# A change to a kernel

A Trainium2 kernel in Tile. Each change is traced through the code before it is run; then its result is given, and at the end why.

## The inputs

From the reference program:

~~~python
D_MODEL = 1024
BATCH = 1
SEQ = 2048
DEPTH = 1
CTX_LEN = 256
GRID_W = 64
MIX_WIDTH = 2 * D_MODEL
CONV_WIDTH = MIX_WIDTH // 2
SSM_WIDTH = MIX_WIDTH - CONV_WIDTH
CONV_TAPS = 31
CONV_PAD = CONV_TAPS // 2
SSM_GROUP = 16
SSM_GROUPS = SSM_WIDTH // SSM_GROUP
SSM_STATE = 64
DT_MIN = 1e-3
DT_MAX = 1e-1
EPS = 1e-6
IN_COLS = 3 * CONV_WIDTH + 2 * SSM_WIDTH
SPLITS = (CONV_WIDTH, 2 * CONV_WIDTH, 3 * CONV_WIDTH, 3 * CONV_WIDTH + SSM_WIDTH)
U_START = 3 * CONV_WIDTH
kernel_name = 'hybrid_conformer_s5_prefix_dit_layer'
_first_inputs = setup_inputs
_narrow_inputs = setup_inputs
~~~

The reference program's inputs, by name, type and shape:

~~~text
x: float32 [1, 2048, 1024]
c: float32 [1, 1024]
ctx: float32 [1, 256, 1024]
c_ctx: float32 [1024]
norm_g: float32 [1, 1024]
w_ada: float32 [1, 1024, 3072]
b_ada: float32 [1, 3072]
w_in: float32 [1, 1024, 5120]
conv_dw: float32 [1, 31, 1024]
conv_db: float32 [1, 1024]
conv_ln_g: float32 [1, 1024]
conv_ln_b: float32 [1, 1024]
ssm_a_re: float32 [1, 2, 64, 64]
ssm_a_im: float32 [1, 2, 64, 64]
ssm_log_dt: float32 [1, 2, 64]
ssm_b_re: float32 [1, 2, 64, 64, 16]
ssm_b_im: float32 [1, 2, 64, 64, 16]
ssm_c_re: float32 [1, 2, 64, 16, 64]
ssm_c_im: float32 [1, 2, 64, 16, 64]
ssm_d: float32 [1, 1024]
ssm_glu_w: float32 [1, 1024, 1024]
ssm_glu_b: float32 [1, 1024]
w_out: float32 [1, 2048, 1024]
final_g: float32 [1024]
~~~

## The kernel

This version passes the check below. Parts that the changes do not touch are left out, as marked.

~~~python
import math
from contextlib import ExitStack
import concourse.bass as bass
import concourse.tile as tile
from concourse import mybir
F32 = mybir.dt.float32
F32R = mybir.dt.float32r
I32 = mybir.dt.int32
AF = mybir.ActivationFunctionType
ALU = mybir.AluOpType
MUL, ADD, SUB = ALU.mult, ALU.add, ALU.subtract
P = 128
D = 1024
SEQ = 2048
CTX = 256
T = 8
NC_ = SEQ // T
NX = CTX // T
NCOL = NC_ + NX
KT = D // P
NB = SEQ // 512
GR = 64
GH = 16
TAPS = 31
PAD = TAPS // 2
GRIDW = 64
ROWS = SEQ // GRIDW
EPS = 1e-6
TOE_PRIO = -600
MAGIC = 12582912.0
TWO_PI = 2.0 * math.pi
S_C, S_NG, S_BA, S_DW, S_DB, S_LG, S_LB, S_GB, S_D = 0, 16, 24, 48, 296, 304, 312, 320, 328
S_W = 344
C_ID, C_INV, C_POS, C_MASK, C_HPI, C_32, C_MAG = 0, 128, 256, 544, 560, 561, 562
C_W = 564
def _rsqrt(nc, pool, v, n, tag):
    it = pool.tile([P, n], I32, tag=f"{tag}i", name=f"{tag}i")
    y = pool.tile([P, n], I32, tag=f"{tag}y", name=f"{tag}y")
    p = pool.tile([P, n], F32, tag=f"{tag}p", name=f"{tag}p")
    nc.vector.tensor_scalar(it, v.bitcast(I32), 1, None, op0=ALU.logical_shift_right)
    nc.vector.tensor_scalar(y, it, -1.0, 1597463007.0, op0=MUL, op1=ADD)
    yf = y.bitcast(F32)
    for _ in range(3):
        nc.vector.scalar_tensor_tensor(p, yf, -0.5, yf, op0=MUL, op1=MUL)
        nc.vector.tensor_tensor(p, p, v, op=MUL)
        nc.vector.scalar_tensor_tensor(yf, p, 1.5, yf, op0=ADD, op1=MUL)
    return yf
class K:
    pass
def build(ctx: ExitStack, tc: tile.TileContext, ins: dict, out: bass.AP):
    nc = tc.nc
    DR = bass.MemoryType.DRAM
    PS = bass.MemoryType.PSUM
    const = ctx.enter_context(tc.tile_pool(name="const", bufs=1))
    dram = ctx.enter_context(tc.tile_pool(name="dram", bufs=1, space=DR))
    wp = ctx.enter_context(tc.tile_pool(name="wp", bufs=2))
    stage = ctx.enter_context(tc.tile_pool(name="stage", bufs=3))
    mm = ctx.enter_context(tc.tile_pool(name="mm", bufs=3, space=PS))
    u_d = [dram.tile([P, SEQ], F32, name=f"u_d{i}") for i in range(KT)]
    uc_d = [dram.tile([P, CTX], F32, name=f"uc_d{i}") for i in range(KT)]
    y_d = [dram.tile([P, SEQ], F32, name=f"y_d{i}") for i in range(KT)]
    sg_d = [dram.tile([P, SEQ], F32, name=f"sg_d{i}") for i in range(KT)]
    cg_d = [dram.tile([P, SEQ], F32, name=f"cg_d{i}") for i in range(KT)]
    cv_d = [dram.tile([P, SEQ], F32, name=f"cv_d{i}") for i in range(KT)]
    toe_d = [dram.tile([P, 240], F32, name=f"toe_d{i}") for i in range(GR // 4)]
    f_d = [dram.tile([P, 2, 4, P], F32, name=f"f_d{i}") for i in range(GR // 4)]
    gate_d = dram.tile([1, D], F32, name="gate_d")
    mix_d = [dram.tile([4, P, 16, P], F32, name=f"mix_d{i}") for i in range(NB)]
    cst = const.tile([P, C_W], F32, name="cst")
    nc.sync.dma_start(cst, ins["consts"])
    sml = const.tile([P, S_W], F32, name="sml")
    nc.sync.dma_start(sml, ins["smalls"])
    ident = cst[:, C_ID:C_ID + P]
    inv = cst[:, C_INV:C_INV + P]
    pos = cst[:, C_POS:C_POS + NCOL]
    mask = cst[:, C_MASK:C_MASK + GH]
    hpi = cst[:, C_HPI:C_HPI + 1]
    lre = const.tile([P, GR, T], F32, name="lre")
    lim = const.tile([P, GR, T], F32, name="lim")
    mag8 = const.tile([P, GR], F32, name="mag8")
    frq = const.tile([P, GR], F32, name="frq")
    frh = const.tile([P, GR], F32, name="frh")
    frl = const.tile([P, GR], F32, name="frl")
    kbr = const.tile([P, GR], F32, name="kbr")
    kbi = const.tile([P, GR], F32, name="kbi")
    ada = const.tile([P, 16, 2], F32, name="ada")
    ga = const.tile([P, KT, 2], F32, name="ga")
    vt, st = nc.vector.tensor_tensor, nc.vector.scalar_tensor_tensor
    vs = nc.vector.tensor_scalar
    act = nc.scalar.activation
    pt = nc.gpsimd.tensor_tensor
    last = [None]
    def mm3(ps, wh, wl, rh, rl, first, end):
        i = nc.tensor.matmul(ps, wh, rh, start=first, stop=False)
        if first and last[0] is not None:
            tc.add_manual_dep(i.ins, last[0].ins.name, mybir.DependencyInfo(
                mybir.DependencyClass.NoSync, mybir.DependencyReason.DATA), reason="order")
        nc.tensor.matmul(ps, wh, rl, start=False, stop=False)
        last[0] = nc.tensor.matmul(ps, wl, rh, start=False, stop=end)
    hh, xraw = {}, {}
    vstack, tstack, xstack, hstack, pstack = (ExitStack() for _ in range(5))
    vp = vstack.enter_context(tc.tile_pool(name="vp", bufs=2))
    tp = tstack.enter_context(tc.tile_pool(name="toe", bufs=1))
    xbp = xstack.enter_context(tc.tile_pool(name="xb", bufs=8))
    hpool = {}
    for nb in (0, 1):
        hpool[nb] = hstack.enter_context(tc.tile_pool(name=f"h{nb}", bufs=1, side="right"))
    nps = pstack.enter_context(tc.tile_pool(name="nps", bufs=1, space=PS))
    order = [None]
    def inorder(i):
        if order[0] is not None:
            tc.add_manual_dep(i.ins, order[0].ins.name, mybir.DependencyInfo(
                mybir.DependencyClass.NoSync, mybir.DependencyReason.DATA), reason="order")
        order[0] = i
    def load_x(pool, nb):
        for k in range(KT):
            xt = pool.tile([P, 512], F32, tag="x", name="xt")
            inorder(nc.sync.dma_start(xt, ins["x_t"][k * P:(k + 1) * P, nb * 512:(nb + 1) * 512]))
            xraw[k, nb] = xt
    def rms(tag, xts, n):
        nt = n // P
        ss = nps.tile([P, n], F32, tag="ss", name="ss")
        for k in range(KT):
            sq = stage.tile([P, n], F32, tag="sa", name="sq")
            act(sq, xts[k], AF.Square)
            q = k % 4
            nc.tensor.matmul(ss[32 * q:32 * q + 32], inv[:, 0:32], sq, start=(k < 4), stop=(k >= 4),
                             skip_group_check=True)
        sc = stage.tile([P, n], F32, tag="sa", name="ssc")
        act(sc, ss, AF.Copy)
        tm = nps.tile([P, nt], F32, tag="misc", name="sst")
        for i in range(nt):
            nc.tensor.matmul(tm[:, i:i + 1], sc[:, i * P:(i + 1) * P], cst[:, C_32:C_32 + 1], start=True, stop=True)
        v = const.tile([P, nt], F32, tag="nv" + tag, name="nv")
        vs(v, tm, EPS, None, op0=ADD)
        rs = _rsqrt(nc, const, v, nt, "nr" + tag)
        rb = nps.tile([P, n], F32, tag="rb", name="rb")
        for i in range(nt):
            dg = stage.tile([P, P], F32, tag="sa", name="dg")
            vs(dg, ident, rs[:, i:i + 1], float(D), op0=MUL, op1=MUL)
            nc.tensor.matmul(rb[:, i * P:(i + 1) * P], inv, dg, start=True, stop=True)
        return rb
    def modulate(xts, rb, n, which, part_of):
        for k in range(KT):
            hi, lo = part_of(k)
            sh_ = ada[:, k, which:which + 1]
            st(xts[k], xts[k], ga[:, k, which:which + 1], rb, op0=MUL, op1=MUL)
            act(hi, xts[k], AF.Identity, bias=sh_)
            st(lo, xts[k], sh_, hi.bitcast(F32), op0=ADD, op1=SUB)
    def xs_of(nb):
        return [xraw[k, nb] for k in range(KT)]
    def part_of(nb):
        def f(k):
            hh[k, nb] = (hpool[nb].tile([P, 512], F32R, tag=f"hi{k}", name="hi"),
                         hpool[nb].tile([P, 512], F32R, tag=f"lo{k}", name="lo"))
            return hh[k, nb]
        return f
    def weights(src, pool=wp, tag=""):
        raw = wp.tile([P, KT, P], F32, tag="wraw", bufs=1, name="wraw")
        nc.sync.dma_start(raw, src)
        return split(raw, pool, tag)
    def split(raw, pool=wp, tag=""):
        hi = pool.tile([P, KT, P], F32R, tag=f"whi{tag}", name="whi")
        lo = pool.tile([P, KT, P], F32R, tag=f"wlo{tag}", name="wlo")
        act(hi, raw, AF.Copy)
        pt(lo, raw, hi.bitcast(F32), op=SUB)
        return hi, lo
    def project(w, rhs, nb):
        ps = mm.tile([P, 512], F32, tag="mm", name="ps")
        for k in range(KT):
            rh, rl = rhs[k, nb]
            mm3(ps, w[0][:, k], w[1][:, k], rh, rl, k == 0, k == KT - 1)
        return ps
    def w_in(ct):
        return weights(ins["w_in"][ct])
    late = K()
    def conv(ct):
        v = vp.tile([P, SEQ], F32, tag="v", name="v")
        row = ct < KT // 2
        if row:
            vq = v.rearrange("p (e c a) -> p a e c", e=2, a=T // 2)
            half = [v.rearrange("p (e r m) -> p e r m", e=2, m=GRIDW // 2)[:, e] for e in range(2)]
        else:
            vq = v.rearrange("p (c a e) -> p a e c", e=2, a=T // 2)
            half = [v.rearrange("p (m e w) -> p e m w", e=2, w=GRIDW)[:, e] for e in range(2)]
        w, w2 = w_in(8 + ct), w_in(ct)
        for nb in range(NB):
            ps = project(w, hh, nb)
            act(vq[:, nb], ps.rearrange("p (j c) -> p j c", j=2), AF.Sigmoid)
            ps = project(w2, hh, nb)
            vt(vq[:, nb], ps.rearrange("p (j c) -> p j c", j=2), vq[:, nb], op=MUL)
            yield
        kw = sml[:, S_DW + TAPS * ct:S_DW + TAPS * (ct + 1)]
        M = GRIDW // 2 if row else ROWS // 2
        shp = [P, ROWS, M] if row else [P, M, GRIDW]
        q_shp = [P, ROWS, M + 1] if row else [P, M + 1, GRIDW]
        def at(t_, lo, hi):
            return t_[:, :, lo:hi] if row else t_[:, lo:hi, :]
        S_ = late.fir.tile(shp, F32, tag="S", name="fS")
        p_ = late.fir.tile(shp, F32, tag="P", name="fP")
        q_ = late.fir.tile(q_shp, F32, tag="Q", name="fQ")
        r_ = late.fir.tile(shp, F32, tag="R", name="fR")
        vt(S_, half[0], half[1], op=ADD)
        tap = (lambda j: kw[:, 2 * j + 15:2 * j + 16], lambda j: kw[:, 2 * j + 14:2 * j + 15],
               lambda j: comb[:, ct, j + 7:j + 8])
        nc.gpsimd.memset(at(q_, 0, 1), 0.0)
        for n, (acc, src, js, o) in enumerate(((p_, half[0], range(-7, 8), 0), (q_, half[1], range(-7, 9), 1),
                                               (r_, S_, range(-7, 9), 0))):
            if n == 1:
                act(at(acc, 1, M + 1), src, AF.Copy, scale=tap[n](0))
            else:
                act(acc, src, AF.Identity, scale=tap[n](0), bias=db[:, n // 2, ct:ct + 1])
            for j in sorted(js, key=abs)[1:]:
                lo_, hi_ = max(-o, -j), min(M, M - j)
                st(at(acc, lo_ + o, hi_ + o), at(src, lo_ + j, hi_ + j), tap[n](j), at(acc, lo_ + o, hi_ + o),
                   op0=MUL, op1=ADD)
        if row:
            y = [v.rearrange("p (a e r b) -> p e r b a", a=T // 2, e=2, r=ROWS)[:, e] for e in range(2)]
            tk = [t_.rearrange("p r (b a) -> p r b a", a=T // 2) for t_ in (p_, r_)]
            qk = [q_[:, :, i:i + M].rearrange("p r (b a) -> p r b a", a=T // 2) for i in range(2)]
        else:
            y = [v.rearrange("p (j m e b) -> p e m b j", j=T, m=M, e=2)[:, e] for e in range(2)]
            tk = [t_.rearrange("p m (b j) -> p m b j", j=T) for t_ in (p_, r_)]
            qk = [q_[:, i:i + M, :].rearrange("p m (b j) -> p m b j", j=T) for i in range(2)]
        vt(y[0], tk[0], qk[0], op=ADD)
        vt(p_, p_, at(q_, 1, M + 1), op=ADD)
        vt(y[1], tk[1], tk[0], op=SUB)
        nc.sync.dma_start(cv_d[ct], v)
        yield
    def scan_in(ct):
        w = w_in(24 + ct)
        for nb in range(NB):
            ps = project(w, hh, nb)
            us = stage.tile([P, 512], F32, tag="sa", name="us")
            act(us.rearrange("p (j c) -> p j c", j=2)[:, ::-1], ps.rearrange("p (j c) -> p j c", j=2), AF.Copy)
            nc.sync.dma_start(u_d[ct][:, (NB - 1 - nb) * 512:(NB - nb) * 512], us)
    def scan_in_ctx(ct, w):
        ps = mm.tile([P, CTX], F32, tag="mm", name="psc")
        for k in range(KT):
            mm3(ps, w[0][:, k], w[1][:, k], late.hch[:, k], late.hcl[:, k], k == 0, k == KT - 1)
        us = stage.tile([P, CTX], F32, tag="sa", name="usc")
        act(us.rearrange("p (j c) -> p j c", j=T)[:, ::-1], ps.rearrange("p (j c) -> p j c", j=T), AF.Copy)
        nc.sync.dma_start(uc_d[ct], us)
    gates = [(16 + ct, cg_d[ct]) for ct in range(KT)] + [(32 + ct, sg_d[ct]) for ct in range(KT)]
    def gate_tile(w, dst, nbs):
        for nb in nbs:
            ps = project(w, hh, nb)
            gs = stage.tile([P, 512], F32, tag="sa", name="gs")
            act(gs, ps, AF.Silu)
            nc.sync.dma_start(dst[:, nb * 512:(nb + 1) * 512], gs)
    with tc.tile_pool(name="wa", bufs=5, side="right") as wap, \
            tc.tile_pool(name="st", bufs=1, side="right") as sp, \
            tc.tile_pool(name="xa", bufs=16, side="right") as xap:
        are = sp.tile([P, GR], F32, name="are")
        aim = sp.tile([P, GR], F32, name="aim")
        ldt = sp.tile([P, GR], F32, name="ldt")
# ... lines 257 to 261 left out
        for i in range(4):
            cr = xbp.tile([P, 2, CTX], F32, tag="x", name="cr")
# ... lines 264 to 266 left out
        for k in range(KT):
            for h in range(2):
                wa = wap.tile([P, 1024], F32, tag="wa", name="wa")
# ... lines 270 to 273 left out
        for ct in range(KT):
            wa = wap.tile([P, KT, P], F32, tag="wa", name="wuc")
# ... lines 276 to 281 left out
        sil = sp.tile([P, KT, 32], F32, name="sil")
# ... lines 283 to 285 left out
        def sm(dt=F32, tag=None):
            cnt[0] += 1
            return sp.tile([P, GR], dt, tag=tag or f"sm{cnt[0]}", name=f"sm{cnt[0]}")
# ... lines 289 to 307 left out
        st(dt_, q, 1.0, s1, op0=ADD, op1=MUL)
        vt(dt_, dt_, s2, op=MUL)
        xr, phi = sm(), sm()
        vt(xr, are, dt_, op=MUL)
        vt(phi, aim, dt_, op=MUL)
        q, s1, s2 = exp_parts(xr)
        mag, em1 = sm(), sm()
        st(mag, q, 1.0, s1, op0=ADD, op1=MUL)
        vt(mag, mag, s2, op=MUL)
        vt(em1, q, s1, op=MUL)
        vt(em1, em1, s2, op=MUL)
        t0 = sm()
        vt(t0, s1, s2, op=MUL)
        vs(t0, t0, 1.0, None, op0=SUB)
        vt(em1, em1, t0, op=ADD)
        vt(t0, mag, mag, op=MUL)
        vt(t0, t0, t0, op=MUL)
        vt(mag8, t0, t0, op=MUL)
        n, ra, r = sm(), sm(), sm()
        vs(n, phi, 1.0 / TWO_PI, MAGIC, op0=MUL, op1=ADD)
        vs(n, n, MAGIC, None, op0=SUB)
# ... lines 329 to 341 left out
        vt(lr1, em1, cs, op=MUL)
        vt(sh, sh, sh, op=MUL)
        st(lr1, sh, -2.0, lr1, op0=MUL, op1=ADD)
        vs(lr, lr1, 1.0, None, op0=ADD)
        vt(li, mag, sn, op=MUL)
        f8, rh = sm(), sm()
        IH = 1.2734375
        IL = T / TWO_PI - IH
        vs(rh, ra, MAGIC / 512.0, MAGIC / 512.0, op0=ADD, op1=SUB)
        vt(ra, ra, rh, op=SUB)
        vs(f8, rh, IH, None, op0=MUL)
        vs(t0, f8, MAGIC, MAGIC, op0=ADD, op1=SUB)
        vt(f8, f8, t0, op=SUB)
        vs(t0, rh, IL, None, op0=MUL)
        st(t0, ra, IH + IL, t0, op0=MUL, op1=ADD)
        st(t0, n, -C3 * T / TWO_PI, t0, op0=MUL, op1=ADD)
        vt(f8, f8, t0, op=ADD)
        vs(t0, f8, MAGIC, MAGIC, op0=ADD, op1=SUB)
        vt(f8, f8, t0, op=SUB)
        nc.vector.tensor_copy(frq, f8)
        vs(frh, f8, 768.0, 768.0, op0=ADD, op1=SUB)
        vt(frl, f8, frh, op=SUB)
# ... lines 364 to 368 left out
        br = tp.tile([P, GR], F32, name="br")
        bi = tp.tile([P, GR], F32, name="bi")
        vt(den, are, are, op=MUL)
        vt(t0, aim, aim, op=MUL)
        vt(den, den, t0, op=ADD)
        nc.vector.reciprocal(den, den)
        vt(br, lr1, are, op=MUL)
        vt(t0, li, aim, op=MUL)
        vt(br, br, t0, op=ADD)
        vt(br, br, den, op=MUL)
        vt(bi, li, are, op=MUL)
        vt(t0, lr1, aim, op=MUL)
        vt(bi, bi, t0, op=SUB)
        vt(bi, bi, den, op=MUL)
        kr, ki = sm(), sm()
        vt(kr, lr, c8, op=MUL)
        vt(t0, li, s8, op=MUL)
        vt(kr, kr, t0, op=ADD)
        vt(ki, li, c8, op=MUL)
        vt(t0, lr, s8, op=MUL)
        vt(ki, ki, t0, op=SUB)
        vt(kbr, kr, br, op=MUL)
        vt(t0, ki, bi, op=MUL)
        vt(kbr, kbr, t0, op=SUB)
        vt(kbi, kr, bi, op=MUL)
        vt(t0, ki, br, op=MUL)
        vt(kbi, kbi, t0, op=ADD)
        pw = [tp.tile([P, GR, T], F32, tag="ff", bufs=2, name="pw") for i in range(2)]
        tw = sp.tile([P, GR, 4], F32, name="tw")
# ... lines 398 to 419 left out
        db = const.tile([P, 2, KT], F32, name="db")
        comb = const.tile([P, KT, 16], F32, name="comb")
# ... lines 422 to 427 left out
        adps = nps.tile([P, 512], F32, tag="misc", name="adps")
# ... lines 429 to 435 left out
        adc = stage.tile([P, 512], F32, tag="sa", name="adc")
        act(adc, adps, AF.Copy)
        adt = nps.tile([P, 4, P], F32, tag="misc", name="adt")
# ... lines 439 to 446 left out
        late.hch = vp.tile([P, KT, CTX], F32R, tag="v", name="hch")
        late.hcl = vp.tile([P, KT, CTX], F32R, tag="v", name="hcl")
        modulate(cxs, rbc, CTX, 1, lambda k: (late.hch[:, k], late.hcl[:, k]))
        rb0 = rms("x", xs_of(0), 512)
        def ctx_in(cts):
            for ct in cts:
                scan_in_ctx(ct, split(uws[ct]))
# ... lines 454 to 461 left out
    hpool[2] = hstack.enter_context(tc.tile_pool(name="h2", bufs=1, side="right", reuse_waits="tile"))
    hpool[3] = hstack.enter_context(tc.tile_pool(name="h3", bufs=1, side="right", reuse_waits="tile"))
# ... lines 464 to 470 left out
    tps = tstack.enter_context(tc.tile_pool(name="tps", bufs=1, space=PS))
    with tc.high_priority(offset=TOE_PRIO):
        tlast = [None]
        for b4 in range(GR // 4):
            g0 = 4 * b4
            bc = tp.tile([P, 4, 4, GH], F32, tag="bc", bufs=2, name="bc")
            for i, nm in enumerate(("b_re", "b_im", "c_re", "c_im")):
                nc.sync.dma_start(bc[:, i], ins[nm][:, g0:g0 + 4, :])
            bb = tp.tile([P, 2, 5, GH], F32, tag="bb", name="bb")
            tb = tp.tile([P, 4, GH], F32, tag="tb", name="tb")
            bbr, bbn = bb[:, 0], bb[:, 1]
            nc.gpsimd.memset(bb[:, :, 4], 0.0)
            a = br[:, g0:g0 + 4].unsqueeze(2).to_broadcast([P, 4, GH])
            b = bi[:, g0:g0 + 4].unsqueeze(2).to_broadcast([P, 4, GH])
            vt(bbr[:, 0:4], bc[:, 0], a, op=MUL)
            vt(tb, bc[:, 1], b, op=MUL)
            vt(bbr[:, 0:4], bbr[:, 0:4], tb, op=SUB)
            vt(bbn[:, 0:4], bc[:, 0], b, op=MUL)
            vt(tb, bc[:, 1], a, op=MUL)
            st(bbn[:, 0:4], bbn[:, 0:4], -1.0, tb, op0=MUL, op1=SUB)
            tz = [tps.tile([P, P], F32, tag=f"tz{d}", name=f"tz{d}") for d in range(2)]
            fs = []
            for h in range(2):
                ff = tp.tile([P, 2, 2, T, GH], F32, tag="ff", bufs=2, name="ff")
                shp = [P, 2, T, GH]
                g_ = slice(g0 + 2 * h, g0 + 2 * h + 2)
                cr, ci = (bc[:, i, 2 * h:2 * h + 2].unsqueeze(2).to_broadcast(shp) for i in (2, 3))
                lr_, li_ = (l[:, g_].unsqueeze(3).to_broadcast(shp) for l in (lre, lim))
                for i, (p, q, op) in enumerate(((lr_, li_, SUB), (li_, lr_, ADD))):
                    pp = tp.tile(shp, F32, tag="pp", bufs=3, name="pp")
                    pt(ff[:, i], cr, p, op=MUL)
                    pt(pp, ci, q, op=MUL)
                    vt(ff[:, i], ff[:, i], pp, op=op)
                nc.sync.dma_start(f_d[b4][:, :, 2 * h:2 * h + 2], ff.rearrange("p i g j h -> p i g (j h)"))
                fs.append(ff)
            for i, w in enumerate((bbr, bbn)):
                for q4 in range(4):
                    for d in range(2):
                        sl = slice(64 * d, 64 * d + 64)
                        m = nc.tensor.matmul(tz[d][32 * q4:32 * q4 + 32],
                                             w[sl, q4:q4 + 2, :].rearrange("p g h -> p (g h)"),
                                             fs[q4 // 2][sl, i, q4 % 2].rearrange("p j h -> p (j h)"),
                                             start=(i == 0), stop=(i == 1), skip_group_check=True)
                        if tlast[0] is not None:
                            tc.add_manual_dep(m.ins, tlast[0].ins.name, mybir.DependencyInfo(
                                mybir.DependencyClass.NoSync, mybir.DependencyReason.DATA), reason="order")
                        tlast[0] = m
            tzs = tp.tile([P, 240], F32, tag="tzs", name="tzs")
            act(tzs[:, 0:128], tz[1], AF.Copy)
            act(tzs[:, 128:240], tz[0][:, 16:128], AF.Copy)
            vt(tzs[:, 112:128], tzs[:, 112:128], tz[0][:, 0:16], op=ADD)
            st(tzs[:, 112:128], mask, sml[:, S_D + b4:S_D + b4 + 1], tzs[:, 112:128], op0=MUL, op1=ADD)
            nc.sync.dma_start(toe_d[b4], tzs)
    with tstack, tc.tile_pool(name="fir", bufs=1, reuse_waits="tile") as late.fir, \
            tc.tile_pool(name="gps", bufs=1, space=PS) as gpp:
        next(c0)
        silg = const.tile([P, KT], F32, name="silg")
        act(silg, sml[:, S_C:S_C + 16:2], AF.Silu)
        gps = gpp.tile([P, 512], F32, name="gps")
        def gate_rows(k):
            for c in range(2):
                wg = stage.tile([P, 512], F32, tag="sa", name="wag")
                nc.sync.dma_start(wg, ins["w_ada"][k * P:(k + 1) * P, 2048 + c * 512:2560 + c * 512])
                nc.tensor.matmul(gps[32 * c:32 * c + 1], silg[:, k:k + 1], wg,
                                 start=(k == 0), stop=(k == KT - 1), skip_group_check=True)
        u = 0
        for i in range(1, KT):
            for _ in conv(i):
                pass
            if i in (1, 2, 4, 6):
                gate_rows(u)
                scan_in(u)
                u += 1
        for i in range(u, KT):
            gate_rows(i)
            scan_in(i)
        for c in range(2):
            gr = stage.tile([1, 512], F32, tag="sa", name="gr")
            act(gr, gps[32 * c:32 * c + 1], AF.Copy)
            nc.sync.dma_start(gate_d[:, c * 512:(c + 1) * 512], gr)
    vstack.close()
    with tc.tile_pool(name="ss", bufs=2, reuse_waits="tile") as s2p, tc.tile_pool(name="ss1", bufs=1, reuse_waits="tile") as s1p, \
            tc.tile_pool(name="ssps", bufs=1, space=PS, reuse_waits="tile") as sps:
        G = 2
        for b in range(GR // G):
            g0 = G * b
            gs_ = slice(g0, g0 + G)
            if b % 2 == 0:
                B_ = [s1p.tile([P, 4, GH], F32, tag=f"B{i}", name=f"B{i}") for i in range(2)]
                for t_, nm in zip(B_, ("b_re", "b_im")):
                    nc.sync.dma_start(t_, ins[nm][:, g0:g0 + 4, :])
                KB = [s2p.tile([P, 4, GH], F32, tag=f"KB{i}", name=f"KB{i}") for i in range(2)]
                kt = s1p.tile([P, 4, GH], F32, tag="kt", name="kt")
                a = kbr[:, g0:g0 + 4].unsqueeze(2).to_broadcast([P, 4, GH])
                c = kbi[:, g0:g0 + 4].unsqueeze(2).to_broadcast([P, 4, GH])
                pt(KB[0], B_[0], a, op=MUL)
                pt(kt, B_[1], c, op=MUL)
                pt(KB[0], KB[0], kt, op=SUB)
                pt(KB[1], B_[0], c, op=MUL)
                pt(kt, B_[1], a, op=MUL)
                pt(KB[1], KB[1], kt, op=ADD)
            h2 = slice((b % 2) * G, (b % 2) * G + G)
            F = s2p.tile([P, 2, G, P], F32, tag="F", name="F")
            nc.sync.dma_start(F, f_d[b // 2][:, :, h2])
            shp = [P, G, T, GH]
            l = [t_[:, gs_].unsqueeze(3).to_broadcast(shp) for t_ in (lre, lim)]
            a = [t_[:, h2].unsqueeze(2).to_broadcast(shp) for t_ in KB]
            X = [s1p.tile(shp, F32, tag=f"X{i}", name=f"X{i}") for i in range(2)]
            xp = s1p.tile(shp, F32, tag="xp", name="xp")
            pt(X[0], a[0], l[0], op=MUL)
            pt(xp, a[1], l[1], op=MUL)
            pt(X[0], X[0], xp, op=SUB)
            pt(X[1], a[0], l[1], op=MUL)
            pt(xp, a[1], l[0], op=MUL)
            pt(X[1], X[1], xp, op=ADD)
            et = sps.tile([P, G, 2, P], F32, tag="et", name="et")
            for g in range(G):
                for i in range(2):
                    nc.tensor.transpose(et[:, g, i], X[i][:, g].rearrange("p j h -> p (j h)"), ident)
            E = s1p.tile([P, G, 2, P], F32, tag="E", name="E")
            act(E, et, AF.Copy)
            sn = s2p.tile([P, G, NCOL], F32, tag="sn", name="sn")
            cs = s2p.tile([P, G, NCOL], F32, tag="cs", name="cs")
            for g in range(G):
                fh, fl = frh[:, g0 + g:g0 + g + 1], frl[:, g0 + g:g0 + g + 1]
                act(cs[:, g], pos, AF.Identity, scale=frq[:, g0 + g:g0 + g + 1], bias=cst[:, C_MAG:C_MAG + 1])
                act(cs[:, g], cs[:, g], AF.Identity, bias=cst[:, C_MAG + 1:C_MAG + 2])
                st(sn[:, g], pos, fh, cs[:, g], op0=MUL, op1=SUB)
                st(sn[:, g], pos, fl, sn[:, g], op0=MUL, op1=ADD)
            vs(sn, sn, -0.5, 0.5, op0=ALU.max, op1=ALU.min)
            act(cs, sn, AF.Abs)
            act(cs, cs, AF.Sin, scale=-6.283185, bias=hpi)
            act(sn, sn, AF.Sin, scale=6.283185)
            U = s2p.tile([P, G, NCOL], F32, tag="U", name="U")
            M = s2p.tile([P, G, P], F32, tag="M", name="M")
            for g in range(G):
# ... lines 607 to 610 left out
                tv = toe_d[gg // 4][32 * (gg % 4):32 * (gg % 4) + GH]
                nc.sync.dma_start(M[:, g], bass.AP(tv.tensor, tv.offset, [[GH, T], [240, GH], [1, P]]))
            S = sps.tile([P, 3, 512], F32, tag="S", name="S")
            Sf = S.rearrange("p a b -> p (a b)")
            for g in range(G):
                for i in range(2):
                    o = (2 * g + i) * NCOL
                    c0 = 0
                    while c0 < NCOL:
                        c1 = min(NCOL, (o + c0) // 512 * 512 + 512 - o)
                        nc.tensor.matmul(Sf[:, o + c0:o + c1], E[:, g, i], U[:, g, c0:c1], start=True, stop=True)
                        c0 = c1
            Sv = Sf[:, 0:2 * G * NCOL].rearrange("p (g i c) -> p g i c", g=G, i=2)
            Sr, Si = Sv[:, :, 0], Sv[:, :, 1]
            W_ = NX + NC_ + NX
            tt = [s1p.tile([P, G, W_], F32, tag=f"t{i}", name=f"t{i}") for i in range(4)]
# ... lines 627 to 634 left out
            for src, dst in ((tt[0], tt[1]), (tt[2], tt[3])):
                for g in range(G):
                    m8 = mag8[:, g0 + g:g0 + g + 1]
                    a, o, i_ = m8[0:64], dst[0:64, g], src[0:64, g]
                    scan(o[:, 0:NX], a.to_broadcast([64, NX]), i_[:, NC_:NCOL], 0.0, op0=MUL, op1=ADD)
                    scan(o[:, NX:NX + NC_ - 1], a.to_broadcast([64, NC_ - 1]), i_[:, 0:NC_ - 1],
                         o[:, NX - 1:NX], op0=MUL, op1=ADD)
                    a, o, i_ = m8[64:128], dst[64:128, g], src[64:128, g]
                    L = NCOL - 1
                    scan(o[:, NX - 1:NX - 1 + L][:, ::-1], a.to_broadcast([64, L]), i_[:, 1:NCOL][:, ::-1], 0.0,
                         op0=MUL, op1=ADD)
            Or, Oi = (tt[i][:, :, NX - 1:NX - 1 + NC_] for i in (1, 3))
            c_, s_ = cs[:, :, 0:NC_], sn[:, :, 0:NC_]
            q0, q1 = tt[0][:, :, 0:NC_], tt[2][:, :, 0:NC_]
            H = [s1p.tile([P, G, NC_], F32, tag=f"H{i}", name=f"H{i}") for i in range(2)]
# ... lines 650 to 655 left out
            Y = sps.tile([P, G, NC_], F32, tag="Y", name="Y")
            for g in range(G):
                nc.tensor.matmul(Y[:, g], M[:, g], U[:, g, 0:NC_], start=True, stop=False)
                nc.tensor.matmul(Y[:, g], F[:, 0, g], H[0][:, g], start=False, stop=False)
                nc.tensor.matmul(Y[:, g], F[:, 1, g], H[1][:, g], start=False, stop=True)
            ys = s1p.tile([P, G, NC_], F32, tag="ys", name="ys")
            act(ys, Y, AF.Gelu_apprx_tanh)
# ... lines 663 to 666 left out
        for ct, dst in gates[:-2]:
            gate_tile(w_in(ct), dst, range(NB))
        ws = [w_in(ct) for ct, _ in gates[-2:]]
        for nb in range(NB):
            for w, (_, dst) in zip(ws, gates[-2:]):
                gate_tile(w, dst, (nb,))
    hstack.close()
    ystack = ExitStack()
    yp = [None, None]
    yp[0] = ystack.enter_context(tc.tile_pool(name="y0", bufs=1, side="right", reuse_waits="tile"))
    gwp = ystack.enter_context(tc.tile_pool(name="gw", bufs=1, side="right", reuse_waits="tile"))
    yp[1] = ystack.enter_context(tc.tile_pool(name="y1", bufs=1, side="right", reuse_waits="tile"))
    lp = ystack.enter_context(tc.tile_pool(name="ln", bufs=1, reuse_waits="tile"))
    gp = ystack.enter_context(tc.tile_pool(name="gl", bufs=2, reuse_waits="tile"))
    lps = ystack.enter_context(tc.tile_pool(name="lnps", bufs=1, space=PS, reuse_waits="tile"))
    yy = {}
    def mixed(nb, k):
        return mix_d[nb].rearrange("t p k q -> p t k q")[:, :, k, :]
    def activated(nb):
        for k in range(KT):
            hi = yp[nb % 2].tile([P, 512], F32R, tag=f"yh{k}", name="yhi")
            lo = yp[nb % 2].tile([P, 512], F32R, tag=f"yl{k}", name="ylo")
            y32 = gp.tile([P, 512], F32, tag="y32", bufs=2, name="y32")
            nc.sync.dma_start(y32, y_d[k][:, nb * 512:(nb + 1) * 512])
            act(hi, y32, AF.Copy)
            vt(lo, y32, hi.bitcast(F32), op=SUB)
            yy[k, nb] = (hi, lo)
    def layer_norm(nb):
        sl = slice(nb * 512, nb * 512 + 512)
        xs = []
        for ct in range(KT):
            if nb % 2 == 0:
                x_ = lp.tile([P, 512], F32, tag=f"lx{ct}", name=f"lx{ct}")
            else:
                if ct % 2 == 0:
                    x2 = wp.tile([P, 2, 512], F32, tag="whi" if ct < 4 else "wlo", name="lx")
                x_ = x2[:, ct % 2]
            nc.sync.dma_start(x_, cv_d[ct][:, sl])
            xs.append(x_)
        sm_ = lp.tile([P, 512], F32, tag="ls", bufs=2, name="lsum")
        pt(sm_, xs[0], xs[1], op=ADD)
        for ct in range(2, KT):
            pt(sm_, sm_, xs[ct], op=ADD)
        mu = lps.tile([P, 512], F32, tag="mu", name="mu")
        nc.tensor.matmul(mu, inv, sm_, start=True, stop=True)
        sq_ = lp.tile([P, 512], F32, tag="ls", bufs=2, name="lsq")
        for ct in range(KT):
            vt(xs[ct], xs[ct], mu, op=SUB)
            if ct == 0:
                act(sq_, xs[ct], AF.Square)
            else:
                s_ = stage.tile([P, 512], F32, tag="sa", name="ls")
                act(s_, xs[ct], AF.Square)
                pt(sq_, sq_, s_, op=ADD)
        va = lps.tile([P, 4], F32, tag="va", name="va")
        for i in range(4):
            nc.tensor.matmul(va[:, i:i + 1], sq_[:, i * P:(i + 1) * P], inv[:, 0:1], start=True, stop=True)
        vv = const.tile([P, 4], F32, tag="nvx", name="vv")
        vs(vv, va, EPS, None, op0=ADD)
        rs = _rsqrt(nc, const, vv, 4, "nrx")
        rb = lps.tile([P, 512], F32, tag="rb", name="rb")
        for i in range(4):
            dg = stage.tile([P, P], F32, tag="sa", name="dgl")
            vs(dg, ident, rs[:, i:i + 1], float(D), op0=MUL, op1=MUL)
            nc.tensor.matmul(rb[:, i * P:(i + 1) * P], inv, dg, start=True, stop=True)
        for ct in range(KT):
            gt = lp.tile([P, 512], F32, tag="lg", bufs=3, name="lg")
            nc.sync.dma_start(gt, cg_d[ct][:, sl])
            vt(xs[ct], xs[ct], rb, op=MUL)
            act(xs[ct], xs[ct], AF.Silu, scale=sml[:, S_LG + ct:S_LG + ct + 1],
                bias=sml[:, S_LB + ct:S_LB + ct + 1])
            vt(xs[ct], xs[ct], gt, op=MUL)
            nc.sync.dma_start(mixed(nb, ct), xs[ct].rearrange("p (t q) -> p t q", q=P))
    gw = []
    activated(0)
    for nb in range(NB):
        layer_norm(nb)
        if nb + 1 < NB:
            activated(nb + 1)
        for ct in range(KT):
            if nb == 0:
                gw.append(weights(ins["glu_w"][ct], gwp, ct))
            gt = gp.tile([P, 512], F32, tag="gg", name="gg")
            nc.sync.dma_start(gt, sg_d[ct][:, nb * 512:(nb + 1) * 512])
            yf = gp.tile([P, 512], F32, tag="yf", name="yf")
            hi, lo = yy[ct, nb]
            vt(yf, hi.bitcast(F32), lo.bitcast(F32), op=ADD)
            ps = project(gw[ct], yy, nb)
            sg = gp.tile([P, 512], F32, tag="gsg", name="gsg")
            act(sg, ps, AF.Sigmoid, bias=sml[:, S_GB + ct:S_GB + ct + 1])
            vt(yf, yf, gt, op=MUL)
            vt(yf, yf, sg, op=MUL)
            nc.sync.dma_start(mixed(nb, KT + ct), yf.rearrange("p (t q) -> p t q", q=P))
    ystack.close()
    with tc.tile_pool(name="wo0", bufs=1, side="right", reuse_waits="tile") as wo0, \
            tc.tile_pool(name="wo1", bufs=1, side="right", reuse_waits="tile") as wo1, \
            tc.tile_pool(name="wo2", bufs=1, side="right", reuse_waits="tile") as wo2, \
            tc.tile_pool(name="ox", bufs=2, reuse_waits="tile") as oxp, \
            tc.tile_pool(name="op1", bufs=1, reuse_waits="tile") as op1, \
            tc.tile_pool(name="op", bufs=2, reuse_waits="tile") as op, \
            tc.tile_pool(name="ops", bufs=3, space=PS, reuse_waits="tile") as ops:
        wo = {}
        for i, k in enumerate(list(range(8, 16)) + list(range(8))):
            wop = wo0 if i < 4 else wo1 if i < 12 else wo2
            if i % 3 == 0:
                raw = wp.tile([P, 1024], F32, tag="wraw", bufs=1, name="wor")
            else:
                raw = oxp.tile([P, 1024], F32, tag="ox", name="wor")
            nc.sync.dma_start(raw, ins["w_out"][k * P:(k + 1) * P, :])
            hi = wop.tile([P, 1024], F32R, tag=f"woh{k}", name="wohi")
            lo = wop.tile([P, 1024], F32R, tag=f"wol{k}", name="wolo")
            act(hi, raw, AF.Copy)
            vt(lo, raw, hi.bitcast(F32), op=SUB)
            wo[k] = (hi, lo)
        gbc = op1.tile([P, 1024], F32, name="gbc")
        fg = op1.tile([P, 1024], F32, name="fg")
        nc.sync.dma_start(gbc, gate_d.broadcast_to([P, 1024]))
        nc.sync.dma_start(fg, ins["b_gate"].broadcast_to([P, 1024]))
        vt(gbc, gbc, fg, op=ADD)
        nc.sync.dma_start(fg, ins["final_g"].broadcast_to([P, 1024]))
        ov = out.rearrange("(c j) d -> j c d", j=T)
        xv = ins["x"].rearrange("(c j) d -> j c d", j=T)
        def mix_in(t_, hf):
            mr = wp.tile([P, 8, P], F32, tag="wlo", name="mr")
            nc.sync.dma_start(mr, mix_d[t_ // 4][t_ % 4][:, 8 * hf:8 * hf + 8])
            mh = op.tile([P, 8, P], F32R, tag="mh", bufs=3, name="mh")
            ml = op.tile([P, 8, P], F32R, tag="ml", bufs=3, name="ml")
            act(mh, mr, AF.Copy)
            vt(ml, mr, mh.bitcast(F32), op=SUB)
            return mh, ml
        def finish(t_, pss):
            xt = oxp.tile([P, 1024], F32, tag="ox", name="ox")
            rows = (t_ // 2, slice((t_ % 2) * P, (t_ % 2 + 1) * P))
            nc.sync.dma_start(xt, xv[rows[0], rows[1], :])
            for hf in range(2):
                cs_ = slice(hf * 512, hf * 512 + 512)
                tm = stage.tile([P, 512], F32, tag="sa", name="tm")
                vt(tm, pss[hf], gbc[:, cs_], op=MUL)
                vt(xt[:, cs_], tm, xt[:, cs_], op=ADD)
            sq = op.tile([P, 1], F32, tag="osq", name="osq")
            jk = op1.tile([P, 1024], mybir.dt.bfloat16, tag="ojk", name="ojk")
            act(jk, xt, AF.Square, accum_out=sq)
            vs(sq, sq, 1.0 / D, EPS, op0=MUL, op1=ADD)
            rs = _rsqrt(nc, op, sq, 1, "ors")
            st(xt, xt, rs, fg, op0=MUL, op1=MUL)
            nc.sync.dma_start(ov[rows[0], rows[1], :], xt)
        for t_ in range(16):
            pool = mm if t_ % 2 == 0 else ops
            pss = [pool.tile([P, 512], F32, tag="mm", name="pso") for _ in range(2)]
            for k8 in (1, 0):
                mh, ml = mix_in(t_, k8)
                for hf in range(2):
                    cs_ = slice(hf * 512, hf * 512 + 512)
                    for k in range(8):
                        w = wo[8 * k8 + k]
                        mm3(pss[hf], mh[:, k], ml[:, k], w[0][:, cs_], w[1][:, cs_],
                            k8 == 1 and k == 0, k8 == 0 and k == 7)
            finish(t_, pss)
_INS = ['x', 'x_t', 'ctx_t', 'w_ada', 'w_in', 'glu_w', 'w_out', 'final_g', 'b_gate', 'a_re', 'a_im', 'log_dt',
        'b_re', 'b_im', 'c_re', 'c_im', 'smalls', 'consts']
def _layout(i):
    import numpy as np
    def chan(v, n):
        return np.asarray(v).reshape(n, P).T
    a = {}
    a['x'] = np.asarray(i['x'])[0]
# ... lines 833 to 835 left out
    a['w_in'] = np.asarray(i['w_in'])[0].reshape(KT, P, 40, P).transpose(2, 1, 0, 3)
    a['glu_w'] = np.asarray(i['ssm_glu_w'])[0].reshape(KT, P, KT, P).transpose(2, 1, 0, 3)
    a['w_out'] = np.asarray(i['w_out'])[0]
    a['final_g'] = np.asarray(i['final_g']).reshape(1, D)
    a['b_gate'] = np.asarray(i['b_ada'])[:, 2 * D:]
# ... lines 841 to 873 left out
def kernel(**inputs):
# ... lines 875 to 879 left out
    arrays, ins = {}, {}
    for name in _INS:
        arr = lay[name]
        arrays[f"in_{name}"] = arr
        ins[name] = nc.dram_tensor(f"in_{name}", arr.shape, mybir.dt.from_np(arr.dtype), kind="ExternalInput").ap()
    out = nc.dram_tensor("out_0", (SEQ, D), F32, kind="ExternalOutput").ap()
# ... lines 886 to 890 left out
~~~

## The check

Each version is built for the chip and then run in the instruction-level simulator with its race detector on. The run must end, and the outputs must be finite and agree with the reference within bounds. A version can fail by a data race, a semaphore race, a deadlock, NaN or inf, wrong values, a read of memory that it has not written, or a refusal by the build. The simulator fills memory that was never written with NaN and refuses most reads of bytes that still belong to an earlier tile. Tile gives a tile its slot at its first write; tiles of one tag take their slots in the order in which the code first writes them, while other ready work may be reordered; a deadlock over slots is found when the kernel is built. The race detector takes semaphore waits and drains, with what follows from them, as order. Queue order serves between TensorE's matmuls and transposes, except in the row-tile case below; on another engine it does not order a compute instruction's write after an earlier compute instruction's read, whatever the distance. It also counts as data races, when nothing orders them, two engines on one PSUM bank and 32-partition quadrant, reads included; two matmuls from different row tiles of one tiling mode into one bank and quadrant; and two Pool instructions in which different Q7 cores both read or both write the same 16 partitions, the cores being counted from each operand's start partition. A wait on an engine's compute instruction covers its earlier compute instructions. Most reads of SBUF or PSUM bytes last written under another tensor's name are refused, padding included.

## Change 1, to the kernel above

~~~diff
--- before.py
+++ after.py
@@ -26,6 +26,7 @@
 GRIDW = 64
 ROWS = SEQ // GRIDW
 EPS = 1e-6
+LN_AT, LN_LOAD = (0, 3, 5), 4
 TOE_PRIO = -600
 MAGIC = 12582912.0
 TWO_PI = 2.0 * math.pi
@@ -537,17 +538,18 @@
         for i in range(1, KT):
             for _ in conv(i):
                 pass
+            if i <= 4:
+                gate_rows(2 * i - 2)
+                gate_rows(2 * i - 1)
             if i in (1, 2, 4, 6):
-                gate_rows(u)
                 scan_in(u)
                 u += 1
-        for i in range(u, KT):
-            gate_rows(i)
-            scan_in(i)
         for c in range(2):
             gr = stage.tile([1, 512], F32, tag="sa", name="gr")
             act(gr, gps[32 * c:32 * c + 1], AF.Copy)
             nc.sync.dma_start(gate_d[:, c * 512:(c + 1) * 512], gr)
+        for i in range(u, KT):
+            scan_in(i)
     vstack.close()
     with tc.tile_pool(name="ss", bufs=2, reuse_waits="tile") as s2p, tc.tile_pool(name="ss1", bufs=1, reuse_waits="tile") as s1p, \
             tc.tile_pool(name="ssps", bufs=1, space=PS, reuse_waits="tile") as sps:
@@ -672,43 +674,48 @@
                 gate_tile(w, dst, (nb,))
     hstack.close()
     ystack = ExitStack()
-    yp = [None, None]
-    yp[0] = ystack.enter_context(tc.tile_pool(name="y0", bufs=1, side="right", reuse_waits="tile"))
-    gwp = ystack.enter_context(tc.tile_pool(name="gw", bufs=1, side="right", reuse_waits="tile"))
-    yp[1] = ystack.enter_context(tc.tile_pool(name="y1", bufs=1, side="right", reuse_waits="tile"))
+    rpool = [ystack.enter_context(tc.tile_pool(name=n, bufs=1, side="right", reuse_waits="tile"))
+             for n in ("y0", "gw0", "gw1", "y1")]
     lp = ystack.enter_context(tc.tile_pool(name="ln", bufs=1, reuse_waits="tile"))
     gp = ystack.enter_context(tc.tile_pool(name="gl", bufs=2, reuse_waits="tile"))
     lps = ystack.enter_context(tc.tile_pool(name="lnps", bufs=1, space=PS, reuse_waits="tile"))
     yy = {}
+    def slot(i, shape, name):
+        return [rpool[i // 4].tile(shape, F32R, tag=f"{n}{i}", name=name + n) for n in ("h", "l")]
     def mixed(nb, k):
         return mix_d[nb].rearrange("t p k q -> p t k q")[:, :, k, :]
     def activated(nb):
         for k in range(KT):
-            hi = yp[nb % 2].tile([P, 512], F32R, tag=f"yh{k}", name="yhi")
-            lo = yp[nb % 2].tile([P, 512], F32R, tag=f"yl{k}", name="ylo")
-            y32 = gp.tile([P, 512], F32, tag="y32", bufs=2, name="y32")
+            if k % 2 == 0:
+                hi2, lo2 = slot((12 if nb % 2 else 0) + k // 2, [P, 2, 512], "y")
+            hi, lo = hi2[:, k % 2], lo2[:, k % 2]
+            y32 = gp.tile([P, 512], F32, tag="y32", name="y32")
             nc.sync.dma_start(y32, y_d[k][:, nb * 512:(nb + 1) * 512])
             act(hi, y32, AF.Copy)
             vt(lo, y32, hi.bitcast(F32), op=SUB)
             yy[k, nb] = (hi, lo)
+    def place(i):
+        tc.add_manual_dep(i.ins, last[0].ins.name, mybir.DependencyInfo(
+            mybir.DependencyClass.NoSync, mybir.DependencyReason.DATA), reason="order")
+        last[0] = i
     def layer_norm(nb):
         sl = slice(nb * 512, nb * 512 + 512)
         xs = []
         for ct in range(KT):
-            if nb % 2 == 0:
-                x_ = lp.tile([P, 512], F32, tag=f"lx{ct}", name=f"lx{ct}")
-            else:
-                if ct % 2 == 0:
+            if ct % 2 == 0:
+                if nb % 2 == 0:
+                    x2 = lp.tile([P, 2, 512], F32, tag=f"lx{ct // 2}", name="lx")
+                else:
                     x2 = wp.tile([P, 2, 512], F32, tag="whi" if ct < 4 else "wlo", name="lx")
-                x_ = x2[:, ct % 2]
-            nc.sync.dma_start(x_, cv_d[ct][:, sl])
-            xs.append(x_)
+            nc.sync.dma_start(x2[:, ct % 2], cv_d[ct][:, sl])
+            xs.append(x2[:, ct % 2])
         sm_ = lp.tile([P, 512], F32, tag="ls", bufs=2, name="lsum")
         pt(sm_, xs[0], xs[1], op=ADD)
         for ct in range(2, KT):
             pt(sm_, sm_, xs[ct], op=ADD)
+        yield
         mu = lps.tile([P, 512], F32, tag="mu", name="mu")
-        nc.tensor.matmul(mu, inv, sm_, start=True, stop=True)
+        place(nc.tensor.matmul(mu, inv, sm_, start=True, stop=True))
         sq_ = lp.tile([P, 512], F32, tag="ls", bufs=2, name="lsq")
         for ct in range(KT):
             vt(xs[ct], xs[ct], mu, op=SUB)
@@ -718,17 +725,19 @@
                 s_ = stage.tile([P, 512], F32, tag="sa", name="ls")
                 act(s_, xs[ct], AF.Square)
                 pt(sq_, sq_, s_, op=ADD)
+        yield
         va = lps.tile([P, 4], F32, tag="va", name="va")
         for i in range(4):
-            nc.tensor.matmul(va[:, i:i + 1], sq_[:, i * P:(i + 1) * P], inv[:, 0:1], start=True, stop=True)
+            place(nc.tensor.matmul(va[:, i:i + 1], sq_[:, i * P:(i + 1) * P], inv[:, 0:1], start=True, stop=True))
         vv = const.tile([P, 4], F32, tag="nvx", name="vv")
         vs(vv, va, EPS, None, op0=ADD)
         rs = _rsqrt(nc, const, vv, 4, "nrx")
+        yield
         rb = lps.tile([P, 512], F32, tag="rb", name="rb")
         for i in range(4):
             dg = stage.tile([P, P], F32, tag="sa", name="dgl")
             vs(dg, ident, rs[:, i:i + 1], float(D), op0=MUL, op1=MUL)
-            nc.tensor.matmul(rb[:, i * P:(i + 1) * P], inv, dg, start=True, stop=True)
+            place(nc.tensor.matmul(rb[:, i * P:(i + 1) * P], inv, dg, start=True, stop=True))
         for ct in range(KT):
             gt = lp.tile([P, 512], F32, tag="lg", bufs=3, name="lg")
             nc.sync.dma_start(gt, cg_d[ct][:, sl])
@@ -737,15 +746,33 @@
                 bias=sml[:, S_LB + ct:S_LB + ct + 1])
             vt(xs[ct], xs[ct], gt, op=MUL)
             nc.sync.dma_start(mixed(nb, ct), xs[ct].rearrange("p (t q) -> p t q", q=P))
-    gw = []
+        yield
+    wo = {}
+    def w_out(i):
+        k = (i + 8) % 16
+        if i % 5 == 0:
+            raw = wp.tile([P, 1024], F32, tag="wraw", bufs=1, name="wor")
+        else:
+            raw = lp.tile([P, 1024], F32, tag=f"lx{i % 5 - 1}", name="wor")
+        nc.sync.dma_start(raw, ins["w_out"][k * P:(k + 1) * P, :])
+        hi, lo = slot(i, [P, 1024], "wo")
+        act(hi, raw, AF.Copy)
+        vt(lo, raw, hi.bitcast(F32), op=SUB)
+        wo[k] = (hi, lo)
+    gw, lns = [], [layer_norm(nb) for nb in range(NB)]
     activated(0)
+    next(lns[0])
     for nb in range(NB):
-        layer_norm(nb)
         if nb + 1 < NB:
             activated(nb + 1)
         for ct in range(KT):
             if nb == 0:
-                gw.append(weights(ins["glu_w"][ct], gwp, ct))
+                raw = wp.tile([P, KT, P], F32, tag="whi" if ct % 3 else "wraw", bufs=2 if ct % 3 else 1, name="gwr")
+                nc.sync.dma_start(raw, ins["glu_w"][ct])
+                hi, lo = slot(4 + ct, [P, KT, P], "gw")
+                act(hi, raw, AF.Copy)
+                pt(lo, raw, hi.bitcast(F32), op=SUB)
+                gw.append((hi, lo))
             gt = gp.tile([P, 512], F32, tag="gg", name="gg")
             nc.sync.dma_start(gt, sg_d[ct][:, nb * 512:(nb + 1) * 512])
             yf = gp.tile([P, 512], F32, tag="yf", name="yf")
@@ -757,27 +784,22 @@
             vt(yf, yf, gt, op=MUL)
             vt(yf, yf, sg, op=MUL)
             nc.sync.dma_start(mixed(nb, KT + ct), yf.rearrange("p (t q) -> p t q", q=P))
+            if ct in LN_AT:
+                next(lns[nb])
+            if ct == LN_LOAD and nb + 1 < NB:
+                next(lns[nb + 1])
+            if nb == NB - 1:
+                if ct < 4:
+                    w_out(ct)
+                if ct > 0:
+                    w_out(ct + 3)
+    for i in range(11, 16):
+        w_out(i)
     ystack.close()
-    with tc.tile_pool(name="wo0", bufs=1, side="right", reuse_waits="tile") as wo0, \
-            tc.tile_pool(name="wo1", bufs=1, side="right", reuse_waits="tile") as wo1, \
-            tc.tile_pool(name="wo2", bufs=1, side="right", reuse_waits="tile") as wo2, \
-            tc.tile_pool(name="ox", bufs=2, reuse_waits="tile") as oxp, \
+    with tc.tile_pool(name="ox", bufs=2, reuse_waits="tile") as oxp, \
             tc.tile_pool(name="op1", bufs=1, reuse_waits="tile") as op1, \
             tc.tile_pool(name="op", bufs=2, reuse_waits="tile") as op, \
             tc.tile_pool(name="ops", bufs=3, space=PS, reuse_waits="tile") as ops:
-        wo = {}
-        for i, k in enumerate(list(range(8, 16)) + list(range(8))):
-            wop = wo0 if i < 4 else wo1 if i < 12 else wo2
-            if i % 3 == 0:
-                raw = wp.tile([P, 1024], F32, tag="wraw", bufs=1, name="wor")
-            else:
-                raw = oxp.tile([P, 1024], F32, tag="ox", name="wor")
-            nc.sync.dma_start(raw, ins["w_out"][k * P:(k + 1) * P, :])
-            hi = wop.tile([P, 1024], F32R, tag=f"woh{k}", name="wohi")
-            lo = wop.tile([P, 1024], F32R, tag=f"wol{k}", name="wolo")
-            act(hi, raw, AF.Copy)
-            vt(lo, raw, hi.bitcast(F32), op=SUB)
-            wo[k] = (hi, lo)
         gbc = op1.tile([P, 1024], F32, name="gbc")
         fg = op1.tile([P, 1024], F32, name="fg")
         nc.sync.dma_start(gbc, gate_d.broadcast_to([P, 1024]))
~~~

### Trace

1. Hunks in the diff's order.
- Constants: `LN_AT, LN_LOAD = (0, 3, 5), 4` fix when the layer-norm pieces are issued.
- Gate rows: `gate_rows` is called in pairs for i = 1..4, the `gr` copies come before the last `scan_in` calls. Touches PSUM `gps`, tag "sa", `gate_d`.
- Right pools: "y0", "gw0", "gw1", "y1", with tags h{i} and l{i} made by `slot`.
- `activated`: two k per tile, [P,2,512], slots 0..3 or 12..15.
- `place`: NoSync chain of the layer-norm matmuls into `last[0]`.
- `layer_norm`: becomes a generator with four yields. The loads use lx0..3 in `lp` (even nb), or wp tags "whi"/"wlo" (odd nb).
- `w_out(i)`: raw in "wraw" or lx{0..3}, result in slot i.
- Main loop: `gwr` raws in wp tags "whi" (ct%3 nonzero) or "wraw"; `next` calls; `w_out` calls in the last nb.
- Output stage: the wo pools and their loop are removed; `wo` is read after `ystack.close()`.

2. Gate rows. i = 1 gives k = 0, 1; i = 2 gives 2, 3; i = 3 gives 4, 5; i = 4 gives 6, 7. All eight are called once, in increasing order, with start at k = 0 and stop at 7. The two groups write partitions 0 and 32 of one bank. These are different quadrants, and the Trainium skill's PSUM page clears bits per bank and quadrant, so they stay independent. `act(gr, gps[...])` follows i = 7, after all of them. The remaining `scan_in` calls are u = 4..7. Sound.

3. Do the slot shapes agree? [P,2,512], [P,KT,P] and [P,1024] in F32R are each 4096 bytes. There are 16 slots of two tiles, 131072 bytes. Before: y0 and y1 were 2 × 16 × 2048 = 65536, and gw was 16 × 4096 = 65536, the same total. In `lp`, eight lx of 2048 become four of 4096, unchanged. Space is therefore equal in this stage.

4. Who still reads a slot that `w_out` takes? In nb = 3 the y tiles are in 12..15, and slots 0..3 held nb = 2, whose projects are already issued. `w_out(0..3)` take those. `w_out(ct+3)` at ct = 1 takes slot 4 = gw[0], last read by the project at ct = 0; at ct = 7 it takes slot 10 = gw[6]. The tail takes 11 = gw[7] and 12..15 after the last project. Each later tile's predecessor has finished its last reader in program order. No cycle here.

5. Raws of `w_out`: the lx tags were last held by layer norm 2, which ends at nb = 2, ct = 5. "wraw" was last used by gwr at ct = 6 of nb = 0. Layer norm 3 is odd and its lx tiles hold whi and wlo only. Sound.

6. Generator counts. The first `next` reaches the yield after the sums. For nb = 0 it comes before the loop; for the others at ct = 4 of the previous nb. Then ct = 0 issues mu, ct = 3 va, ct = 5 rb and the rest up to the last yield. Four nexts against four yields, so no StopIteration.

7. PSUM of the interleaved matmuls: mu, va and rb have their own tiles in `lps`, and `place` sits between complete project calls. No accumulation group in a shared bank is disturbed.

8. wp tag "whi", two slots of 4096 bytes. First writes in code order during nb = 0:
- ct = 0: gwr in wraw.
- ct = 1: gwr1 in whi. ct = 2: gwr2 in whi.
- ct = 3: wraw.
- ct = 4: gwr4 in whi; at the end of the trip `if ct == LN_LOAD and nb + 1 < NB: next(lns[nb + 1])` starts layer norm 1. It is odd, so `wp.tile([P, 2, 512], F32, tag="whi" if ct < 4 else "wlo"...)` writes lx pair 0 and lx pair 1, both in whi, and pairs 2 and 3 in wlo.
- ct = 5: 5 % 3 = 2, so gwr5 asks for whi. ct = 7: 7 % 3 = 1, whi again.
When can gwr5 get a slot? It is the third whi tile after gwr4, so lx pair 0 or pair 1 must be released first.

9. When is lx pair 0 released? A release depends on every accessor. After the first yield come `vt(xs[ct], xs[ct], mu, op=SUB)`, the rb product, Silu and the `mixed` DMA, all reached in nb = 1 (ct = 0 and ct = 5). The first needs mu of layer norm 1, from `place(nc.tensor.matmul(mu, inv, sm_, ...))`.

10. Can that matmul run before gwr5? `place` makes it depend on `last[0]`, which is the last matmul of the project at nb = 1, ct = 0. In `mm3` the first matmul of each project depends on the previous `last[0]`, so the chain goes back through nb = 0, ct = 7, 6, 5. The project at nb = 0, ct = 5 reads gw[5], written by `act(hi, raw, AF.Copy)` and `pt(lo, raw, ...)` from gwr5. In addition, the project at nb = 1 itself reads no whi tile, but the chain alone suffices.

11. Is there an escape by reordering? gwr5 cannot precede lx pair 0, because tiles of one tag are first written in code order. Pair 1 holds the other slot with the same lifetime. So gwr5 waits for the release of pair 0 or pair 1, either pair for mu of layer norm 1, mu for project(nb 0, ct 5), and that for gwr5. The cycle is closed, and it is present on every schedule.

12. "wlo": gwr never takes it, so no cycle there. lx0..3 for layer norm 2 are loaded at nb = 1, ct = 4, after layer norm 0 ended at nb = 0, ct = 5. Sound.

13. Output stage: `ystack.close()` frees the right pools while `wo` is read by `mm3`. The new pools are on the left: ox 8 KiB, op1 10 KiB, op 24 KiB plus small tiles, about where lp (26 KiB) and gp (16 KiB) were. They do not evidently reach the right side. Whether the builder refuses access to a tile of a closed pool is not shown by the printed lines, and the Trainium skill does not say; it stays a lesser possible fault.

14. Weighing: the gate rows, slot reuse and generator counts hold. The read of `wo` after the close is uncertain. The whi cycle of steps 8 to 11 is certain and involves only slot waits and data and order dependencies, so the build should find it while allocating slots. The forecast is a deadlock, at gwr for ct = 5 of nb = 0.

Verdict before the run: it deadlocks (chance of passing: 3 in 100).

### Result

The version deadlocked.

~~~text
DeadlockException: Deadlock detected!
Tile wor_12025 (needed by I-12026, InstDMACopy from kernel.py::757) is waiting for a slot of tag 'wraw' of pool 'wp' (bufs=1); all of that tag's slots are held by wor_11933.
Tile lx_11689 (needed by I-11690, InstDMACopy from kernel.py::710) is waiting for a slot of tag 'wlo' of pool 'wp' (bufs=2); all of that tag's slots are held by lx_10777, lx_10780.
Tile gwr_10791 (needed by I-10792, InstDMACopy from kernel.py::771) is waiting for a slot of tag 'whi' of pool 'wp' (bufs=2); all of that tag's slots are held by lx_10771, lx_10774.
Tile lg_10862 (needed by I-10863, InstDMACopy from kernel.py::743) is waiting for a slot of tag 'lg' (without tag= or offset=, a tile's tag is its name) of pool 'ln' (bufs=3); all of that tag's slots are held by lg_10844, lg_10850, lg_10856.
Tile lx_11236 (needed by I-11237, InstDMACopy from kernel.py::710) is waiting for a slot of tag 'lx0' of pool 'ln' (bufs=1); all of that tag's slots are held by lx_10457.
Tile lx_11239 (needed by I-11240, InstDMACopy from kernel.py::710) is waiting for a slot of tag 'lx1' of pool 'ln' (bufs=1); all of that tag's slots are held by lx_10460.
Tile lx_11242 (needed by I-11243, InstDMACopy from kernel.py::710) is waiting for a slot of tag 'lx2' of pool 'ln' (bufs=1); all of that tag's slots are held by lx_10463.
Tile lx_11245 (needed by I-11246, InstDMACopy from kernel.py::710) is waiting for a slot of tag 'lx3' of pool 'ln' (bufs=1); all of that tag's slots are held by lx_10466.
Tile y32_10984 (needed by I-10985, InstDMACopy from kernel.py::693) is waiting for a slot of tag 'y32' (without tag= or offset=, a tile's tag is its name) of pool 'gl' (bufs=2); all of that tag's slots are held by y32_10974, y32_10978.
Tile yh_10972 (needed by I-10976, InstActivation from kernel.py::694) is waiting for a slot of tag 'h0' of pool 'y0' (bufs=1); all of that tag's slots are held by yh_10417.
[cut]
~~~

## Trying a fix

Steps 8 to 11 of the trace found it: `gwr_10791` is the raw of ct = 5, and `lx_10771` and `lx_10774` are layer norm 1's pairs 0 and 1, filling both "whi" slots. A repair must keep every later `gwr` off "whi"; the visible remaining waits (message cut) lie downstream.

~~~diff
--- before.py
+++ after.py
@@ -768,5 +768,6 @@
         for ct in range(KT):
             if nb == 0:
-                raw = wp.tile([P, KT, P], F32, tag="whi" if ct % 3 else "wraw", bufs=2 if ct % 3 else 1, name="gwr")
+                in_whi = ct % 3 and ct <= LN_LOAD
+                raw = wp.tile([P, KT, P], F32, tag="whi" if in_whi else "wraw", bufs=2 if in_whi else 1, name="gwr")
                 nc.sync.dma_start(raw, ins["glu_w"][ct])
                 hi, lo = slot(4 + ct, [P, KT, P], "gw")
~~~

The raws of ct = 5, 6 and 7 now take "wraw", each released by its own `act` and `pt`, so none waits for layer norm 1. In "whi" only raws 1, 2 and 4 precede the `lx` pairs. Tags, buffer counts and sizes stay, so space is unchanged. The remaining risk is a fault that the deadlock hid, chiefly the read of `wo` after `ystack.close()`; tracing reached the scheduler, which speaks for it. Chance of passing: 83 in 100.

The patched version passed the check.

The run shows that taking raws 5 and 7 out of `whi` ends the deadlock, and that reading `wo` after `ystack.close()` is accepted. It was not run on a chip. The patch cures the fault; raws 5 and 7 give up the two buffers of `whi` and share the one of `wraw` with raw 6, which was there already. "must keep every later `gwr` off" overstates: loading layer norm 1 after ct = 7 would also break the cycle. "only raws 1, 2 and 4 precede" is false: `tag=f"whi{tag}"` also served `w_in`.

## Why change 1 failed

The deciding rule is stated by the check: tiles of one tag are first written in the order in which the code writes them. A request that follows holders in that order cannot overtake them, even when their release depends on it.

Before change 1, `weights` put its raw in `wraw`, and `layer_norm(nb)` ran whole before the projects of the same `nb`, so no `gwr` raw followed a waiting `lx` tile.

On a chip. The build stops while the instructions are being ordered, so no program exists and nothing reaches a chip.

The trace in hindsight. Steps 8 to 11 decided it and hold. In step 13 the sizes recount: the `gp` tags y32, gg, yf and gsg have two buffers of 2048 bytes each, 16 KiB, and `lp` is 16 + 4 + 6 = 26 KiB. Its open doubt, reading `wo` after `ystack.close()`, is settled by the passing run: the patched version keeps that read, and neither the build nor the simulator refused it. The patched version also keeps the gate-row order of step 2, the slot map of steps 3 and 4 and the generator counts of step 6, and passed with them. Step 5's last `gwr` in "wraw" is at ct = 6 in the failing version and at ct = 7 in the patched one, still before `w_out` uses that tag.

To carry over. When a new user joins a tag, or the code order of its first writes changes, list those writes in code order and ask whether the release of the holders depends, through data or order edges of any kind, on work that needs a later tile of that tag.
